# A change to a kernel

A Trainium2 kernel in raw Bass. Each change is traced through the code before it is run; then its result is given, and at the end why.

## The inputs

From the reference program:

~~~python
D_MODEL = 1024
BATCH = 1
SEQ = 1024
DEPTH = 1
HEAD_DIM = 64
SWA_Q_HEADS = 8
SWA_KV_HEADS = 2
SWA_GROUP = SWA_Q_HEADS // SWA_KV_HEADS
WINDOW = 128
SWA_BLOCK = 128
DIFF_HEADS = 4
DIFF_QBLOCK = 128
ROPE_THETA = 10000.0
N_EXPERTS = 32
TOP_K = 4
D_FF = D_MODEL
SWIGLU_LIMIT = 7.0
SWIGLU_ALPHA = 1.702
MOE_BLOCK = 128
RMS_EPS = 1e-5
SWA_Q_W = SWA_Q_HEADS * HEAD_DIM
SWA_KV_W = SWA_KV_HEADS * HEAD_DIM
DIFF_QK_W = DIFF_HEADS * 2 * HEAD_DIM
DIFF_V_W = DIFF_HEADS * 2 * HEAD_DIM
IN_SPLITS = (SWA_Q_W, SWA_KV_W, SWA_KV_W, DIFF_QK_W, DIFF_QK_W, DIFF_V_W, D_MODEL, D_MODEL)
IN_WIDTH = sum(IN_SPLITS)
kernel_name = "hybrid_swa_sink_diffattn_gated_moe"
_drawn_inputs = setup_inputs
def setup_inputs(seed: int = 0) -> dict:
    key = jax.random.key(seed)
    ks = jax.random.split(key, 22)
    n = lambda k, shape, s: jax.random.normal(k, shape, jnp.float32) * s
    L, D, E, F = DEPTH, D_MODEL, N_EXPERTS, D_FF
    return {
        "x": n(ks[0], (BATCH, SEQ, D), 1.0),
        "attn_norm_g": 1.0 + n(ks[1], (L, D), 0.01),
        "w_in": n(ks[2], (L, D, IN_WIDTH), D ** -0.5),
        "b_in": n(ks[3], (L, IN_WIDTH), 0.02),
        "swa_sinks": n(ks[4], (L, SWA_Q_HEADS), 0.5),
        "diff_lambda_q1": n(ks[5], (L, HEAD_DIM), 0.1),
        "diff_lambda_k1": n(ks[6], (L, HEAD_DIM), 0.1),
        "diff_lambda_q2": n(ks[7], (L, HEAD_DIM), 0.1),
        "diff_lambda_k2": n(ks[8], (L, HEAD_DIM), 0.1),
        "diff_subln_g": 1.0 + n(ks[9], (L, 2 * HEAD_DIM), 0.01),
        "w_swa_out": n(ks[10], (L, SWA_Q_W, D), SWA_Q_W ** -0.5),
        "w_diff_out": n(ks[11], (L, DIFF_V_W, D), DIFF_V_W ** -0.5),
        "w_o": n(ks[12], (L, D, D), D ** -0.5),
        "ffn_norm_g": 1.0 + n(ks[13], (L, D), 0.01),
        "router_w": n(ks[14], (L, D, E), D ** -0.5),
        "router_b": n(ks[15], (L, E), 0.01),
        "w1": n(ks[16], (L, E, D, 2 * F), D ** -0.5),
        "b1": n(ks[17], (L, E, 2 * F), 0.01),
        "w2": n(ks[18], (L, E, F, D), F ** -0.5),
        "b2": n(ks[19], (L, E, D), 0.01),
        "final_norm_g": 1.0 + n(ks[20], (D,), 0.01),
    }
def setup_inputs(seed=0):
    import zlib
    import numpy as np
    out = dict(_drawn_inputs(seed))
    spreads = {}
    factors = {'swa_sinks': 7.391,
     'diff_lambda_q1': 29.08,
     'diff_subln_g': 7.894,
     'b1': 8.0,
     'b2': 46.537,
     'final_norm_g': 200.0,
     'ffn_norm_g': 2.922,
     'router_b': 8.872}
    for name, (base, spread) in spreads.items():
        noise = np.random.default_rng([zlib.crc32(name.encode()), seed]).standard_normal(out[name].shape)
        drawn = base * np.exp(spread * noise) if base else spread * noise
        out[name] = __import__('jax').numpy.asarray(drawn.astype(out[name].dtype))
    for name, factor in factors.items():
        out[name] = (out[name] * factor).astype(out[name].dtype)
    return out
~~~

## The kernel

This version passes the check below. Parts that the changes do not touch are left out, as marked.

~~~python
import numpy as np
from contextlib import ExitStack
import concourse.bass as bass
from concourse import mybir
F32 = mybir.dt.float32
BF16 = mybir.dt.bfloat16
I32 = mybir.dt.int32
U32 = mybir.dt.uint32
ALU = mybir.AluOpType
ACT = mybir.ActivationFunctionType
AX = mybir.AxisListType
P = 128
D = 1024
S = 1024
NT = S // P
KD = D // P
HD = 64
SWA_HEADS, SWA_KV = 8, 2
DIFF_HEADS = 4
NEXP, TOPK = 32, 4
FF = 1024
EPS = 1e-5
ATT_SCALE = HD ** -0.5
LAM_INIT = 0.8 - 0.6
NEG = -1.0e30
C_QA, C_KA, C_VA, C_QB, C_KB, C_VB, C_GA, C_GB, C_END = 0, 512, 640, 768, 1280, 1792, 2304, 3328, 4352
# ... lines 27 to 34 stand in the diff
    causal = np.where(k <= q, 0.0, NEG).astype(np.float32)
    before = np.where(k > q, 0.0, NEG).astype(np.float32)
    pos = np.arange(S, dtype=np.float32)
    inv = np.float32(10000.0) ** (-np.arange(0, HD, 2, dtype=np.float32) / np.float32(HD))
    ang = (pos[:, None] * inv[None, :].astype(np.float32)).astype(np.float32)
    c, s = np.cos(ang).astype(np.float32), np.sin(ang).astype(np.float32)
    cos = np.concatenate([c, c], 1).reshape(NT, P, HD).transpose(1, 0, 2).reshape(P, NT * HD)
    sin = np.concatenate([-s, s], 1).reshape(NT, P, HD).transpose(1, 0, 2).reshape(P, NT * HD)
# ... lines 43 to 48 stand in the diff
        return list(range(i + 1))
    return [i - 1, i] if i else [0]
def program(nc, a):
    with ExitStack() as kept:
# ... lines 53 to 59 stand in the diff
    tabs, rope = shape_constants()
    tabs_d = nc.inline_tensor(tabs, name="masks_table").ap()
    rope_d = nc.inline_tensor(rope, name="rope_table").ap()
    ctx = ExitStack()
    with ctx:
        def sb(name, shape, dt=F32):
            return ctx.enter_context(nc.sbuf_tensor(name, shape, dt))
        def sem(name):
            return ctx.enter_context(nc.semaphore(name))
        pair = [ctx.enter_context(nc.psum_tensor(f"pair{i}", [P, 1024], F32)) for i in range(2)]
        bank = [pair[i // 2][:, 512 * (i % 2):512 * (i % 2 + 1)] for i in range(4)]
        bank += [ctx.enter_context(nc.psum_tensor(f"bank{i}", [P, 512], F32))[:, :] for i in range(4, 8)]
        ident, causal, band = tabs_s[:, 0:P], tabs_s[:, 2 * P:3 * P], tabs_s[:, P:3 * P]
        small = sb("small", [P, 256])
        eps_c = small[:, 0:1]
        ss1, rms1, rstd1 = small[:, 8:16], small[:, 16:24], small[:, 24:32]
        lam_s, lam_e, neg_lam = small[:, 32:34], small[:, 34:36], small[:, 36:37]
        mx, nm, lsum, rinv = small[:, 40:44], small[:, 44:48], small[:, 48:52], small[:, 52:60]
        sink_e, coef = small[:, 60:64], small[:, 64:66]
# ... lines 79 to 86 stand in the diff
        cos_s = early[:, D + NCAT:D + NCAT + NT * HD].rearrange("p (t d) -> p t d", t=NT)
        sin_s = early[:, D + NCAT + NT * HD:].rearrange("p (t d) -> p t d", t=NT)
        reg_qa = sb("reg_qa", [P, 4096])
        reg_qb = sb("reg_qb", [P, 4096])
        reg_ka = sb("reg_ka", [P, 2048])
        reg_p = reg_r[:, 0:8192]
        reg_w = reg_r[:, 8192:16384]
        reg_kv = reg_r[:, 16384:]
        reg_g = sb("reg_g", [P, 2048])
        hT = reg_h[:, :].rearrange("p (k n) -> p k n", k=KD)
        x2 = reg_h[:, :].rearrange("p (t n) -> p t n", t=NT)
        qaT = reg_qa[:, :].rearrange("p (j n) -> p j n", j=4)
        qbT = reg_qb[:, :].rearrange("p (j n) -> p j n", j=4)
        kaT = reg_ka[:, 0:1024]
        va = reg_ka[:, 1024:2048].rearrange("p (t e) -> p t e", t=NT)
        kbT = reg_kv[:, 0:4096].rearrange("p (j n) -> p j n", j=4)
# ... lines 103 to 109 stand in the diff
        hn = [reg_p[:, 2048 + i * 1024:2048 + (i + 1) * 1024] for i in range(2)]
        junk = reg_p[:, 4096:5120]
# ... lines 112 to 114 left out
        probs = [[reg_p[:, (2 * b + c) * 1024:(2 * b + c + 1) * 1024] for c in range(2)] for b in range(2)]
        pT = [reg_p[:, 4096 + b * 1024:4096 + (b + 1) * 1024] for b in range(2)]
# ... lines 117 to 122 stand in the diff
        rms_ready = sem("rms_ready")
        h_ready = sem("h_ready")
        h_turned = sem("h_turned")
        hT_act, hT_dve = sem("hT_act"), sem("hT_dve")
        w_in_s = [sem("w_in0"), sem("w_in1")]
        proj_done, proj_taken = sem("proj_done"), sem("proj_taken")
# ... lines 129 to 142 stand in the diff
        NPROJ = len(CHUNKS) * NT
        block = ctx.enter_context(nc.Block())
        @block.sync
        def _(sp):
            sp.dma_start(xin[0], x_d[0]).then_inc(x_in[0], 16)
            sp.dma_start(g1_b, a["attn_norm_g"][0].partition_broadcast(P)).then_inc(first_in, 16)
            sp.dma_start(tabs_s[:, :], tabs_d).then_inc(first_in, 16)
            sp.dma_start(xin[1], x_d[1]).then_inc(x_in[1], 16)
            def load_chunk(c):
                at, n = CHUNKS[c]
                if c >= 2:
                    sp.wait_ge(proj_done, NT * (c - 1))
                sp.dma_start(wch[c % 2][:, 0:8 * n].rearrange("p (k n) -> p k n", k=KD),
                             w_in_d[:, :, at:at + n]).then_inc(w_in_s[c % 2], 16)
            load_chunk(0)
            for t in range(2, NT):
                sp.wait_ge(h_ready, t - 1)
                sp.dma_start(xin[t % 2], x_d[t]).then_inc(x_in[t % 2], 16)
                if t == 3:
                    sp.dma_start(early[:, D + NCAT:], rope_d).then_inc(rope_in, 16)
                    sp.dma_start(bias_b, a["b_in"][0, 0:NCAT].partition_broadcast(P)).then_inc(rope_in, 16)
# ... lines 164 to 170 stand in the diff
                    sp.dma_start(gate_bias[:, 4 * n:4 * n + 4],
                                 a["b_in"][0, C_GA + 512 * n:C_GA + 512 * (n + 1)].rearrange("(k p) -> p k", p=P)).then_inc(late_in, 16)
# ... lines 173 to 200 stand in the diff
                act.wait_ge(x_in[t % 2], 16 * (t // 2 + 1))
                act.activation(junk, xin[t % 2], ACT.Square, accum_out=ss1[:, t:t + 1])
                act.drain()
                act.activation(rms1[:, t:t + 1], ss1[:, t:t + 1], ACT.Sqrt, bias=eps_c, scale=1.0 / D).then_inc(rms_ready, 1)
            def store_h(t):
                act.wait_ge(h_turned, 2 * t + 1)
                act.activation(hT[:, 0:4, t * P:(t + 1) * P], bank[4 + 2 * (t % 2)][:, :].rearrange("p (k n) -> p k n", k=4),
                               ACT.Copy).then_inc(hT_act, 1)
            act.wait_ge(lam_dot, 1)
            def store_qk(n):
# ... lines 211 to 216 left out
                else:
                    dst = {0: qaT, 2: qbT, 3: kbT}[c]
                    act.activation(dst[:, :, blk], b[:, :].rearrange("p (j n) -> p j n", j=4), ACT.Copy).then_inc(qk_stored, 1)
# ... lines 220 to 229 left out
            act.activation(lam_e, lam_s, ACT.Exp).then_inc(lam_exp, 1)
            def exps(u):
                kind, i, j = UNITS[u]
                n = len(keys_of(UNITS[u])) * P
# ... lines 234 to 273 stand in the diff
            def norm(t):
                dve.wait_ge(rms_ready, t + 1)
                dve.reciprocal(rstd1[:, t:t + 1], rms1[:, t:t + 1])
# ... lines 277 to 279 left out
                dve.scalar_tensor_tensor(out=hn[t % 2], in0=xin[t % 2], scalar=rstd1[:, t:t + 1], in1=g1_b,
                                         op0=ALU.mult, op1=ALU.mult).then_inc(h_ready, 1)
# ... lines 282 to 285 left out
            def bias_and_rope(n):
                c, t = divmod(n, NT)
                at, w = CHUNKS[c]
# ... lines 289 to 319 left out
                else:
                    dve.tensor_tensor(o[:, 0:w], x[:, 0:w], r[:, 0:w], ALU.add).then_inc(rope_ready, 1)
# ... lines 322 to 331 left out
            dve.wait_ge(late_in, N_LATE)
            for n in range(2):
                dve.tensor_tensor_reduce(junk_o[:, n * HD:(n + 1) * HD], lamv[:, 2 * n * HD:(2 * n + 1) * HD],
# ... lines 335 to 379 stand in the diff
                                         op0=ALU.mult, op1=ALU.mult)
                dve.drain()
                pr = probs[u % 2]
                dve.scalar_tensor_tensor(out=pr[0][:, 0:n], in0=pr[1][:, 0:n], scalar=coef[:, 0:1], in1=pr[0][:, 0:n],
                                         op0=ALU.mult, op1=ALU.add).then_inc(mix_ready, 1)
# ... lines 385 to 435 stand in the diff
                    dve.wait_ge(gate_sig, 2 * m + br + 1)
                    dve.wait_ge(y_ready, 2 * m + br + 1)
                    g = sg[m % 2][br]
                    ins = dve.tensor_tensor(g, g, bank[2 + br + 2 * (m % 2)], ALU.mult)
                dve.drain()
                dve.tensor_tensor(mixT[:, d, half * 512:(half + 1) * 512], sg[m % 2][0], sg[m % 2][1], ALU.add).then_inc(mix_done, 1)
        @block.tensor
        def _(pe):
            pe.wait_ge(first_in, N_FIRST)
            def turn_h(t):
                pe.wait_ge(h_ready, t + 1)
                for half in range(2):
                    if t >= 2:
                        pe.wait_ge(hT_act if half == 0 else hT_dve, t - 1)
# ... lines 450 to 453 left out
            def project(n):
# ... lines 455 to 463 left out
                wv = wch[c % 2][:, 0:8 * w].rearrange("p (k n) -> p k n", k=KD)
# ... lines 465 to 486 left out
            turn_rope(NPROJ - 1)
            def scores(u):
# ... lines 489 to 542 stand in the diff
                if u < NU:
                    scores(u)
                if u >= 2:
# ... lines 546 to 589 stand in the diff
NPAD = 168
NBLOCKS = S * TOPK // QB + NEXP
# ... lines 592 to 594 left out
FG = FF // NG
# ... lines 596 to 619 left out
def expert_half(nc, a, tabs_s, reg_h, reg_r, x_back):
# ... lines 621 to 625 left out
    ident = tabs_s[:, 0:P]
# ... lines 627 to 631 left out
    with ExitStack() as ctx:
        def sb(name, shape, dt=F32):
            return ctx.enter_context(nc.sbuf_tensor(name, shape, dt))
        def sem(name):
            return ctx.enter_context(nc.semaphore(name))
        bank = [ctx.enter_context(nc.psum_tensor(f"xbank{i}", [P, 512], F32)) for i in range(8)]
        x2 = reg_h[:, :].rearrange("p (t n) -> p t n", t=NT)
        mixT = reg_r[:, 8192:16384].rearrange("p (k n) -> p k n", k=KD)
# ... lines 640 to 657 left out
        tok = sb("tok", [P, 65], I32)
# ... lines 659 to 681 left out
        gl, ul, sg = (stage[:, 2 * D + n * FG:2 * D + (n + 1) * FG] for n in range(3))
# ... lines 683 to 733 left out
        block = ctx.enter_context(nc.Block())
# ... lines 735 to 805 left out
        def _(pool):
            pool.dma_start(bcs[:, :], bc_d).then_inc(order_in, 16)
            pool.wait_ge(const_in, 32)
            pool.wait_ge(tab_in, 16)
            for t in range(NT):
                pool.wait_ge(place_ready, t + 1)
                for k in range(TOPK):
                    at = t * TOPK + k
                    pool.indirect_dma_start(out=tab_d, out_offset=bass.IndirectOffsetOnAxis(ap=posi[:, at:at + 1].bitcast(U32), axis=0),
                                            in_=pay[:, t, k, :], in_offset=None).then_inc(tab_out, 16)
            def gather(n, b, half, reused):
                pool.wait_ge(idx_in[b], half * 64 + 64)
                if reused:
                    pool.wait_ge(xT_ready, n - 1)
                pool.tensor_tensor(idxg[b][:, :], idxa[:, bass.ds(n, 1), 0], group, ALU.add).then_inc(idxg_ready, 1)
                pool.wait_ge(idxg_ready, n + 1)
                pool.sem_inc(gather_go, 1)
                pool.indirect_dma_start(out=xg[b], out_offset=None, in_=xn_parts,
                                        in_offset=bass.IndirectOffsetOnAxis(ap=idxg[b][:, :].bitcast(U32), axis=0)).then_inc(xg_in[b], 16)
            def scatter(n, b):
                pool.wait_ge(y_taken, n + 3)
                pool.wait_ge(rows_added, n * 16 + 32)
                pool.tensor_tensor(idxs[b][:, :], idxa[:, bass.ds(n, 1), 0], group, ALU.add).then_inc(idxs_ready, 1)
                pool.wait_ge(idxs_ready, n + 1)
                pool.sem_inc(scatter_go, 1)
                pool.indirect_dma_start(out=acc_parts, out_offset=bass.IndirectOffsetOnAxis(ap=idxs[b][:, :].bitcast(U32), axis=0),
                                        in_=yrow[b], in_offset=None, compute_op=ALU.add).then_inc(rows_added, 16)
            for n in range(2):
                pool.dma_start(spare[:, 8 + n:9 + n], fcs[0:1, n:n + 1]).then_inc(rows_added, 16)
            pool.wait_ge(zero_out, 32)
            pool.wait_ge(acc_out, 16 * NT)
            for n in range(2):
                pool.wait_ge(xn_out[n], 16 * NT // 2)
            gather(0, 0, 0, False)
            gather(1, 1, 0, False)
            gather(2, 0, 1, True)
            n_iters = block_iters(pool)
            with pool.Fori(0, PAIRS) as i:
                with pool.If(i < n_iters):
                    gather(i * 2 + 3, 1, i + 1, True)
                    scatter(i * 2, 0)
                    gather(i * 2 + 4, 0, i + 2, True)
                    scatter(i * 2 + 1, 1)
            scatter(n_iters * 2, 0)
            pool.wait_ge(xg_in[0], n_iters * 16 + 32)
            pool.wait_ge(xg_in[1], n_iters * 16 + 16)
        @block.scalar
        def _(act):
# ... lines 854 to 866 left out
            for t in range(NT + 4):
                if t >= 4:
                    act.wait_ge(top_ready, t - 3)
                    act.activation(ex[:, t - 4, :], top[:, t - 4, 0:TOPK], ACT.Exp, bias=ntop[:, t - 4:t - 3],
                                   accum_out=exs[:, t - 4:t - 3]).then_inc(ex_ready, 1)
# ... lines 872 to 914 left out
        def _(dve):
# ... lines 916 to 918 left out
            def split_bias(whole, left, parts):
# ... lines 920 to 925 left out
                dve.drain()
                dve.tensor_tensor(whole[64:96, :], left[64:96, :], parts[64:96, :], ALU.subtract)
# ... lines 928 to 935 stand in the diff
                    dve.tensor_tensor(v, v, bank[2 + half][:, :], ALU.add).then_inc(x2_done, 1)
            def norm(t):
# ... lines 938 to 941 left out
                dve.reciprocal(rstd2[:, t:t + 1], rms2[:, t:t + 1])
# ... lines 943 to 1203 left out
~~~

## The check

Each version is built for the chip and then run in the instruction-level simulator with its race detector on. The run must end, and the outputs must be finite and agree with the reference within bounds. A version can fail by a data race, a semaphore race, a deadlock, NaN or inf, wrong values, a read of memory that it has not written, or a refusal by the build. The simulator fills memory that was never written with NaN and refuses most reads of bytes that still belong to an earlier tile.

## Change 1, to the kernel above

~~~diff
--- before.py
+++ after.py
@@ -27,8 +27,10 @@
 NCAT = C_GA
 CHUNKS = [(C_QA, 512), (C_KA, 256), (C_QB, 512), (C_KB, 512), (C_VB, 512)]
 TURNED_CHUNKS = 4
-UNITS = [(kind, i, j) for i in range(NT) for j in range(4) for kind in ("swa", "diff")]
+UNITS = [(kind, i, j) for i in range(NT) for kind, j in [("swa", 0)] + [("diff", j) for j in range(4)]]
 NU = len(UNITS)
+AHEAD = 4
+FILLS = [2] * 15 + [2, 2, 2, 1, 1] * 2 + [2, 2, 1, 1, 1] + [2, 1, 1, 1, 1] + [1, 1, 1, 1, 1]
 def shape_constants():
     q, k = np.arange(P)[:, None], np.arange(P)[None, :]
     ident = np.eye(P, dtype=np.float32)
@@ -43,6 +45,18 @@
     return np.ascontiguousarray(np.concatenate([ident, before, causal], 1)), np.ascontiguousarray(np.concatenate([cos, sin], 1))
 def units_before(kind, u):
     return sum(1 for x in UNITS[:u] if x[0] == kind)
+def exps_before(u):
+    return 2 * u + units_before("swa", u)
+def low_turns(u):
+    return u + units_before("swa", u)
+def high_turns(u):
+    return sum((2 if i else 0) if kind == "swa" else (1 if i > 3 else 0) for kind, i, _ in UNITS[:u])
+SLABS = [(d, 0) for d in range(AHEAD)] + [(d, 1) for d in range(AHEAD)] + [(d, br) for d in range(AHEAD, KD) for br in range(2)]
+SLOT_OF = [(n + 2, 1) if n < 2 else (n, 2) if n < 4 else (n % 4, n // 4 + (1 if n % 4 > 1 else 0)) for n in range(len(SLABS))]
+def gates_of(m):
+    return [1] if m // 2 < AHEAD else [0, 1]
+def gates_before(m, br):
+    return sum(len(gates_of(x)) for x in range(m)) + gates_of(m).index(br)
 def keys_of(unit):
     kind, i, _ = unit
     if kind == "diff":
@@ -53,7 +67,7 @@
         tabs_s = kept.enter_context(nc.sbuf_tensor("tabs_s", [P, 3 * P], F32))
         reg_h = kept.enter_context(nc.sbuf_tensor("reg_h", [P, 8192], F32))
         reg_r = kept.enter_context(nc.sbuf_tensor("reg_r", [P, 3 * 8192], F32))
-        x_back = kept.enter_context(nc.semaphore("x_back"))
+        x_back = [kept.enter_context(nc.semaphore(f"x_back{t}")) for t in range(NT)]
         attention_half(nc, a, tabs_s, reg_h, reg_r, x_back)
         expert_half(nc, a, tabs_s, reg_h, reg_r, x_back)
 def attention_half(nc, a, tabs_s, reg_h, reg_r, x_back):
@@ -79,8 +93,10 @@
         ssb, rmsb, rstdb = small[:, 72:104], small[:, 104:136], small[:, 136:168]
         sinks, neg_sinks = small[:, 168:176], small[:, 176:184]
         gate_bias = small[:, 184:200]
+        mx8, nm8, ls8 = small[:, 200:208], small[:, 208:216], small[:, 216:224]
+        se8, sk8, r8 = small[:, 224:232], small[:, 232:240], small[:, 240:248]
+        sub_c = small[:, 248:249]
         lamv = sb("lamv", [P, 4 * HD])
-        subln = sb("subln", [P, 2 * HD])
         early = sb("early", [P, D + NCAT + 2 * NT * HD])
         g1_b = early[:, 0:D]
         bias_b = early[:, D:D + NCAT]
@@ -103,7 +119,6 @@
         vb = reg_kv[:, 4096:8192].rearrange("p (t e) -> p t e", t=NT)
         wo_s = reg_kv.rearrange("p (k n) -> p k n", k=KD)
         wch = [reg_w[:, i * 4096:(i + 1) * 4096] for i in range(2)]
-        oan = reg_w[:, 0:4096].rearrange("p (t j e) -> p t j e", t=NT, j=4)
         obn = reg_w[:, 4096:8192].rearrange("p (t j e) -> p t j e", t=NT, j=4)
         mixT = reg_w.rearrange("p (k n) -> p k n", k=KD)
         xin = [reg_p[:, i * 1024:(i + 1) * 1024] for i in range(2)]
@@ -117,6 +132,9 @@
         junk_o = reg_p[:, 6144:6144 + P]
         w_sd = reg_p.rearrange("p (a j n) -> p a j n", a=2, j=4)
         ring = [reg_ka[:, 0:1024], reg_ka[:, 1024:2048], reg_g[:, 0:1024], reg_g[:, 1024:2048]]
+        pT_s = [early[:, c * 1024:(c + 1) * 1024] for c in range(2)]
+        diag = [early[:, 2048 + c * 512:2048 + (c + 1) * 512].rearrange("p (j q) -> p j q", j=4) for c in range(2)]
+        junk_q = early[:, 3072:3072 + P]
         sg = [[early[:, (2 * b + c) * 512:(2 * b + c + 1) * 512] for c in range(2)] for b in range(2)]
         first_in, rope_in, late_in = sem("first_in"), sem("rope_in"), sem("late_in")
         x_in = [sem("x_in0"), sem("x_in1")]
@@ -129,14 +147,18 @@
         rope_ready, rope_turned, qk_stored = sem("rope_ready"), sem("rope_turned"), sem("qk_stored")
         lam_dot, lam_exp = sem("lam_dot"), sem("lam_exp")
         score_ready, max_ready, exp_ready = sem("score_ready"), sem("max_ready"), sem("exp_ready")
-        mix_ready, p_turned = sem("mix_ready"), sem("p_turned")
+        sinks_ready, r_ready, diag_ready = sem("sinks_ready"), sem("r_ready"), sem("diag_ready")
+        mix_ready, low_turned, high_turned = sem("mix_ready"), sem("low_turned"), sem("high_turned")
         pT_act, pT_dve = sem("pT_act"), sem("pT_dve")
         pv_ready, o_taken = sem("pv_ready"), sem("o_taken")
-        subln_rms, subln_done = sem("subln_rms"), sem("subln_done")
-        o_turned, oaT_ready, obT_ready = sem("o_turned"), sem("oaT_ready"), sem("obT_ready")
+        fill_done, fill_taken = sem("fill_done"), sem("fill_taken")
+        subln_rms, scale_ready = sem("subln_rms"), sem("scale_ready")
+        o_turned, obT_ready = sem("o_turned"), sem("obT_ready")
         wsd_in, wo_in = sem("wsd_in"), sem("wo_in")
         gw_in = [sem(f"gw_in{i}") for i in range(4)]
         gate_ready, gate_sig, y_ready, mix_done = sem("gate_ready"), sem("gate_sig"), sem("y_ready"), sem("mix_done")
+        def gate_bank(m, br):
+            return bank[br + 6 * (m % 2)]
         x_d = a["x"][0].rearrange("(t p) n -> t p n", p=P)
         w_in_d = a["w_in"][0].rearrange("(k p) n -> p k n", p=P)
         N_FIRST, N_ROPE, N_LATE = 2 * 16, 2 * 16, 10 * 16
@@ -164,7 +186,8 @@
             load_chunk(1)
             for n, name in enumerate(("diff_lambda_q1", "diff_lambda_k1", "diff_lambda_q2", "diff_lambda_k2")):
                 sp.dma_start(lamv[:, n * HD:(n + 1) * HD], a[name][0].partition_broadcast(P)).then_inc(late_in, 16)
-            sp.dma_start(subln[:, :], a["diff_subln_g"][0].partition_broadcast(P)).then_inc(late_in, 16)
+            with nc.allow_non_contiguous_dma(reason="128 gains, one for a partition"):
+                sp.dma_start(sub_c, a["diff_subln_g"][0].rearrange("(p o) -> p o", o=1)).then_inc(late_in, 16)
             sp.dma_start(sinks, a["swa_sinks"][0].partition_broadcast(P)).then_inc(late_in, 16)
             with nc.allow_non_contiguous_dma(reason="2048 gate biases, one for a partition"):
                 for n in range(4):
@@ -173,28 +196,54 @@
             for c in range(2, len(CHUNKS)):
                 load_chunk(c)
             w_ga_gb = [a["w_in"][0, :, at:at + D].rearrange("(k p) n -> p k n", p=P) for at in (C_GA, C_GB)]
+            def load_gate(n):
+                d, br = SLABS[n]
+                slot, _ = SLOT_OF[n]
+                sp.dma_start(ring[slot].rearrange("p (k n) -> p k n", k=KD),
+                             w_ga_gb[br][:, :, d * P:(d + 1) * P]).then_inc(gw_in[slot], 16)
+            load_gate(0)
+            load_gate(1)
+            for n in (2, 3):
+                sp.wait_ge(fill_done, 2 * (n - 1))
+                load_gate(n)
+            sp.wait_ge(pv_ready, UNITS.index(("swa", NT - 1, 0)) + 1)
+            load_gate(4)
+            load_gate(5)
+            for n in (6, 7):
+                sp.wait_ge(fill_done, 2 * (n - 3))
+                load_gate(n)
+            w_swa = a["w_swa_out"][0].rearrange("(g j d) n -> g d j n", g=2, j=4)
             sp.wait_ge(pv_ready, NU)
-            def load_gate(g):
-                if g >= 4:
-                    d, br = (g - 4) // 2, g % 2
-                    sp.wait_ge(gate_ready, 4 * d + 3 + br)
-                d, br = g // 2, g % 2
-                sp.dma_start(ring[g % 4].rearrange("p (k n) -> p k n", k=KD),
-                             w_ga_gb[br][:, :, d * P:(d + 1) * P]).then_inc(gw_in[g % 4], 16)
-            for g in range(2):
-                load_gate(g)
-            w_swa = a["w_swa_out"][0].rearrange("(g j d) n -> g d j n", g=2, j=4)
-            sp.wait_ge(o_taken, NU)
             for g in range(2):
                 sp.dma_start(w_sd[64 * g:64 * g + 64, 0, :, :], w_swa[g]).then_inc(wsd_in, 16)
             sp.dma_start(w_sd[:, 1, :, :], a["w_diff_out"][0].rearrange("(j p) n -> p j n", p=P)).then_inc(wsd_in, 16)
-            for g in range(2, 4):
-                load_gate(g)
             sp.dma_start(wo_s, a["w_o"][0].rearrange("(k p) n -> p k n", p=P)).then_inc(wo_in, 16)
-            for g in range(4, 2 * KD):
-                load_gate(g)
-            sp.wait_ge(gate_ready, 4 * KD)
-            sp.dma_start(x2, a["x"][0].rearrange("(t p) n -> p t n", p=P)).then_inc(x_back, 16)
+            for n in range(8, len(SLABS)):
+                d, br = SLABS[n - 4]
+                sp.wait_ge(gate_ready, gates_before(2 * d + 1, br) + 1)
+                load_gate(n)
+            sp.wait_ge(gate_ready, gates_before(2 * KD - 1, 1) + 1)
+            for t in range(NT):
+                sp.dma_start(x2[:, t, :], x_d[t]).then_inc(x_back[t], 16)
+        @block.gpsimd
+        def _(pool):
+            filled = [sum(FILLS[:u + 1]) // KD for u in range(NU)]
+            taken = 0
+            for u in range(NU):
+                kind, i, j = UNITS[u]
+                if kind == "swa":
+                    pool.wait_ge(r_ready, i + 1)
+                    if i:
+                        pool.wait_ge(low_turned, low_turns(u))
+                        pool.wait_ge(high_turned, high_turns(u))
+                    for c in range(2):
+                        pool.tensor_tensor(diag[c], ident.unsqueeze(1).to_broadcast([P, 4, P]),
+                                           r8[:, 4 * c:4 * c + 4].unsqueeze(2).to_broadcast([P, 4, P]), ALU.mult).then_inc(diag_ready, 1)
+                while taken < filled[u]:
+                    d, half = divmod(taken, 2)
+                    taken += 1
+                    pool.wait_ge(fill_done, taken)
+                    pool.tensor_copy(mixT[:, d, half * 512:(half + 1) * 512], bank[7]).then_inc(fill_taken, 1)
         @block.scalar
         def _(act):
             def norm_rms(t):
@@ -234,40 +283,70 @@
                 for c in range(2):
                     act.wait_ge(max_ready, 2 * u + c + 1)
                     if c == 0 and u >= 2:
-                        act.wait_ge(p_turned, 2 * (u - 1))
-                    s = 2 * (u % 2) + c
-                    act.activation(probs[u % 2][c][:, 0:n], pair[c][:, 0:n], ACT.Exp, bias=nm[:, s:s + 1],
-                                   scale=ATT_SCALE, accum_out=lsum[:, s:s + 1]).then_inc(exp_ready, 1)
+                        act.wait_ge(low_turned, low_turns(u - 1))
+                        act.wait_ge(high_turned, high_turns(u - 1))
                     if kind == "swa":
-                        head = j + 4 * c
-                        act.activation(sink_e[:, s:s + 1], sinks[:, head:head + 1], ACT.Exp, bias=nm[:, s:s + 1]).then_inc(exp_ready, 1)
+                        for h in range(4):
+                            at = 4 * c + h
+                            ins = act.activation(probs[u % 2][c][:, h * n:(h + 1) * n], pair[c][:, h * n:(h + 1) * n], ACT.Exp,
+                                                 bias=nm8[:, at:at + 1], scale=ATT_SCALE, accum_out=ls8[:, at:at + 1])
+                        ins.then_inc(exp_ready, 1)
+                    else:
+                        s = 2 * (u % 2) + c
+                        act.activation(probs[u % 2][c][:, 0:n], pair[c][:, 0:n], ACT.Exp, bias=nm[:, s:s + 1],
+                                       scale=ATT_SCALE, accum_out=lsum[:, s:s + 1]).then_inc(exp_ready, 1)
+                if kind == "swa":
+                    act.wait_ge(sinks_ready, i + 1)
+                    act.activation(se8, sk8, ACT.Exp).then_inc(exp_ready, 1)
             def store_p(u):
-                kind = UNITS[u][0]
-                n = len(keys_of(UNITS[u])) * P * (2 if kind == "swa" else 1)
-                act.wait_ge(p_turned, 2 * u + 1)
+                kind, i, j = UNITS[u]
+                if kind == "swa":
+                    for c in range(2):
+                        act.wait_ge(low_turned, low_turns(u) + c + 1)
+                        act.activation(pT_s[c][:, 0:512], bank[4][:, :], ACT.Copy).then_inc(pT_act, 1)
+                    return
+                w = min(len(keys_of(UNITS[u])) * P, 512)
+                act.wait_ge(low_turned, low_turns(u) + 1)
                 if u >= 2:
                     act.wait_ge(pv_ready, u - 1)
-                w = min(n, 512)
                 act.activation(pT[u % 2][:, 0:w], bank[4][:, 0:w], ACT.Copy).then_inc(pT_act, 1)
+            def finish(u):
+                kind, i, j = UNITS[u]
+                act.wait_ge(pv_ready, u + 1)
+                if kind == "swa":
+                    act.activation(qaT[:, :, i * P:(i + 1) * P], bank[6][:, :].rearrange("p (j q) -> p j q", j=4),
+                                   ACT.Copy).then_inc(o_taken, 1)
+                    return
+                r = rinv[:, 2 * (u % 4):2 * (u % 4) + 1]
+                act.activation(junk_q, bank[6][:, 0:P], ACT.Square, scale=r, accum_out=ssb[:, 4 * i + j:4 * i + j + 1])
+                act.activation(obn[:, i, j, :], bank[6][:, 0:P], ACT.Copy, scale=r).then_inc(o_taken, 1)
             act.wait_ge(late_in, N_LATE)
-            for u in range(NU + 1):
+            for u in range(NU + 2):
                 if u < NU:
                     exps(u)
-                if u >= 1:
+                if 1 <= u <= NU:
                     store_p(u - 1)
-            act.wait_ge(o_taken, NU)
+                if u >= 2:
+                    finish(u - 2)
+            act.drain()
             act.activation(rmsb, ssb, ACT.Sqrt, bias=eps_c, scale=1.0 / (2 * HD)).then_inc(subln_rms, 1)
             for i in range(NT):
-                act.wait_ge(o_turned, 2 * i + 1)
-                act.activation(qaT[:, :, i * P:(i + 1) * P], bank[2 * (i % 2)][:, :].rearrange("p (j n) -> p j n", j=4),
-                               ACT.Copy).then_inc(oaT_ready, 1)
-            for s in range(4 * KD):
-                d, br = s // 4, s % 2
-                act.wait_ge(gate_ready, s + 1)
-                if s >= 4:
-                    act.wait_ge(mix_done, s // 2 - 1)
-                act.activation(sg[(s // 2) % 2][br], bank[br][:, :], ACT.Sigmoid,
-                               bias=gate_bias[:, 8 * br + d:8 * br + d + 1]).then_inc(gate_sig, 1)
+                act.wait_ge(o_turned, i + 1)
+                act.activation(qbT[:, :, i * P:(i + 1) * P], bank[4 + i % 2].rearrange("p (j q) -> p j q", j=4),
+                               ACT.Copy, scale=sub_c).then_inc(obT_ready, 1)
+            for m in range(2 * KD):
+                d, half = m // 2, m % 2
+                for br in range(2):
+                    if br in gates_of(m):
+                        act.wait_ge(gate_ready, gates_before(m, br) + 1)
+                        src = gate_bank(m, br)
+                    else:
+                        act.wait_ge(fill_taken, m + 1)
+                        src = mixT[:, d, half * 512:(half + 1) * 512]
+                    if m >= 2:
+                        act.wait_ge(mix_done, m - 1)
+                    act.activation(sg[m % 2][br], src, ACT.Sigmoid,
+                                   bias=gate_bias[:, 8 * br + d:8 * br + d + 1]).then_inc(gate_sig, 1)
         @block.vector
         def _(dve):
             dve.memset(eps_c, EPS).then_inc(lam_dot, 1)
@@ -335,45 +414,51 @@
                                          lamv[:, (2 * n + 1) * HD:(2 * n + 2) * HD], 1.0, 0.0, ALU.mult, ALU.add,
                                          lam_s[:, n:n + 1]).then_inc(lam_dot, 1)
             dve.tensor_scalar(neg_sinks, sinks, -1.0, None, ALU.mult)
-            dve.tensor_scalar(subln[:, :], subln[:, :], 1.0 - LAM_INIT, None, ALU.mult)
+            dve.tensor_scalar(sub_c, sub_c, 1.0 - LAM_INIT, None, ALU.mult)
             dve.wait_ge(lam_exp, 1)
             dve.tensor_tensor(neg_lam, lam_e[:, 1:2], lam_e[:, 0:1], ALU.subtract)
             dve.drain()
             dve.tensor_scalar(neg_lam, neg_lam, -LAM_INIT, None, ALU.add)
             def maxima(u):
                 kind, i, j = UNITS[u]
-                keys = keys_of(UNITS[u])
+                n = len(keys_of(UNITS[u])) * P
                 for c in range(2):
+                    dve.wait_ge(score_ready, 2 * u + c + 1)
+                    if kind == "swa":
+                        for h in range(4):
+                            v = pair[c][:, h * n:(h + 1) * n]
+                            dve.tensor_tensor_reduce(v, v, band if n > P else causal, 1.0, NEG, ALU.add, ALU.max,
+                                                     mx8[:, 4 * c + h:4 * c + h + 1])
+                        dve.drain()
+                        dve.scalar_tensor_tensor(out=nm8[:, 4 * c:4 * c + 4], in0=mx8[:, 4 * c:4 * c + 4], scalar=-ATT_SCALE,
+                                                 in1=neg_sinks[:, 4 * c:4 * c + 4], op0=ALU.mult, op1=ALU.min).then_inc(max_ready, 1)
+                        continue
                     s = 2 * (u % 2) + c
-                    dve.wait_ge(score_ready, 2 * u + c + 1)
-                    n = len(keys) * P
-                    masked = 2 * P if kind == "swa" and i else P
-                    v = pair[c][:, n - masked:n]
-                    dve.tensor_tensor_reduce(v, v, band if masked > P else causal, 1.0, NEG, ALU.add, ALU.max, mx[:, s:s + 1])
-                    if n > masked:
-                        dve.tensor_reduce(coef[:, c:c + 1], pair[c][:, 0:n - masked], AX.X, ALU.max)
+                    v = pair[c][:, n - P:n]
+                    dve.tensor_tensor_reduce(v, v, causal, 1.0, NEG, ALU.add, ALU.max, mx[:, s:s + 1])
+                    if n > P:
+                        dve.tensor_reduce(coef[:, c:c + 1], pair[c][:, 0:n - P], AX.X, ALU.max)
                     dve.drain()
-                    if kind == "swa":
-                        head = j + 4 * c
-                        dve.tensor_scalar(nm[:, s:s + 1], mx[:, s:s + 1], -ATT_SCALE, neg_sinks[:, head:head + 1],
-                                          ALU.mult, ALU.min).then_inc(max_ready, 1)
-                    elif n > masked:
+                    if n > P:
                         dve.tensor_scalar(nm[:, s:s + 1], mx[:, s:s + 1], coef[:, c:c + 1], -ATT_SCALE, ALU.max, ALU.mult).then_inc(max_ready, 1)
                     else:
                         dve.tensor_scalar(nm[:, s:s + 1], mx[:, s:s + 1], -ATT_SCALE, None, ALU.mult).then_inc(max_ready, 1)
-            def exp_count(u):
-                return 2 * u + 2 * units_before("swa", u)
+                if kind == "swa":
+                    dve.drain()
+                    dve.tensor_tensor(sk8, sinks, nm8, ALU.add).then_inc(sinks_ready, 1)
             def mix(u):
                 kind, i, j = UNITS[u]
                 n = len(keys_of(UNITS[u])) * P
-                dve.wait_ge(exp_ready, exp_count(u + 1))
+                dve.wait_ge(exp_ready, exps_before(u + 1))
+                if kind == "swa":
+                    dve.tensor_tensor(ls8, ls8, se8, ALU.add)
+                    dve.drain()
+                    if i:
+                        dve.wait_ge(diag_ready, 2 * i)
+                    dve.reciprocal(r8, ls8).then_inc(r_ready, 1)
+                    return
                 s = 2 * (u % 2)
                 r = rinv[:, 2 * (u % 4):2 * (u % 4) + 2]
-                if kind == "swa":
-                    dve.tensor_tensor(lsum[:, s:s + 2], lsum[:, s:s + 2], sink_e[:, s:s + 2], ALU.add)
-                    dve.drain()
-                    dve.reciprocal(r, lsum[:, s:s + 2]).then_inc(mix_ready, 1)
-                    return
                 dve.reciprocal(r, lsum[:, s:s + 2])
                 dve.drain()
                 dve.scalar_tensor_tensor(out=coef[:, 0:1], in0=lsum[:, s:s + 1], scalar=neg_lam, in1=r[:, 1:2],
@@ -385,51 +470,30 @@
             def store_p(u):
                 kind, i, j = UNITS[u]
                 n = len(keys_of(UNITS[u])) * P
-                if kind == "swa" or n <= 512:
-                    return
-                dve.wait_ge(p_turned, 2 * u + 2)
-                if u >= 2:
-                    dve.wait_ge(pv_ready, u - 1)
-                dve.tensor_copy(pT[u % 2][:, 512:n], bank[5][:, 0:n - 512]).then_inc(pT_dve, 1)
-            def finish(u):
-                kind, i, j = UNITS[u]
-                dve.wait_ge(pv_ready, u + 1)
-                r = rinv[:, 2 * (u % 4):2 * (u % 4) + 2]
-                o = bank[6 + u % 2]
-                if kind == "swa":
+                if kind == "swa" and i:
                     for c in range(2):
-                        ins = dve.tensor_scalar(oan[:, i, j, c * HD:(c + 1) * HD], o[:, c * HD:(c + 1) * HD], r[:, c:c + 1], None, ALU.mult)
-                    ins.then_inc(o_taken, 1)
-                else:
-                    dve.tensor_scalar(obn[:, i, j, :], o[:, 0:P], r[:, 0:1], None, ALU.mult)
-                    dve.drain()
-                    dve.tensor_tensor_reduce(junk_o, obn[:, i, j, :], obn[:, i, j, :], 1.0, 0.0, ALU.mult, ALU.add,
-                                             ssb[:, 4 * i + j:4 * i + j + 1]).then_inc(o_taken, 1)
-            for u in range(NU + 2):
+                        dve.wait_ge(high_turned, high_turns(u) + c + 1)
+                        dve.tensor_copy(pT_s[c][:, 512:1024], bank[5][:, :]).then_inc(pT_dve, 1)
+                elif kind == "diff" and n > 512:
+                    dve.wait_ge(high_turned, high_turns(u) + 1)
+                    if u >= 2:
+                        dve.wait_ge(pv_ready, u - 1)
+                    dve.tensor_copy(pT[u % 2][:, 512:n], bank[5][:, 0:n - 512]).then_inc(pT_dve, 1)
+            for u in range(NU + 1):
                 if 1 <= u <= NU:
                     mix(u - 1)
                 if u < NU:
                     maxima(u)
                 if 1 <= u <= NU:
                     store_p(u - 1)
-                if u >= 2:
-                    finish(u - 2)
             dve.wait_ge(subln_rms, 1)
             dve.reciprocal(rstdb, rmsb)
             dve.drain()
             for i in range(NT):
-                o = obn[:, i, :, :]
-                dve.tensor_tensor(o, o, rstdb[:, 4 * i:4 * i + 4].unsqueeze(2).to_broadcast([P, 4, P]), ALU.mult)
-                dve.drain()
-                dve.tensor_tensor(o, o, subln[:, :].unsqueeze(1).to_broadcast([P, 4, P]), ALU.mult).then_inc(subln_done, 1)
-                if i >= 1:
-                    dve.wait_ge(o_turned, 2 * i)
-                    dve.tensor_copy(qbT[:, :, (i - 1) * P:i * P],
-                                    bank[1 + 2 * ((i - 1) % 2)][:, :].rearrange("p (j n) -> p j n", j=4)).then_inc(obT_ready, 1)
-            i = NT
-            dve.wait_ge(o_turned, 2 * i)
-            dve.tensor_copy(qbT[:, :, (i - 1) * P:i * P],
-                            bank[1 + 2 * ((i - 1) % 2)][:, :].rearrange("p (j n) -> p j n", j=4)).then_inc(obT_ready, 1)
+                if i >= 2:
+                    dve.wait_ge(o_turned, i - 1)
+                dve.tensor_tensor(diag[i % 2], ident.unsqueeze(1).to_broadcast([P, 4, P]),
+                                  rstdb[:, 4 * i:4 * i + 4].unsqueeze(2).to_broadcast([P, 4, P]), ALU.mult).then_inc(scale_ready, 1)
             for m in range(2 * KD):
                 d, half = m // 2, m % 2
                 for br in range(2):
@@ -489,54 +553,106 @@
                 kind, i, j = UNITS[u]
                 keys = keys_of(UNITS[u])
                 k0, n = keys[0] * P, len(keys) * P
+                if kind == "swa":
+                    for c in range(2):
+                        if u >= 1:
+                            pe.wait_ge(exp_ready, exps_before(u - 1) + c + 1)
+                    for h in range(4):
+                        for c in range(2):
+                            ins = pe.matmul(pair[c][:, h * n:(h + 1) * n], qaT[64 * c:64 * c + 64, h, i * P:(i + 1) * P],
+                                            kaT[64 * c:64 * c + 64, k0:k0 + n], start=True, stop=True)
+                            if h == 3:
+                                ins.then_inc(score_ready, 1)
+                    return
                 for c in range(2):
                     if u >= 1:
-                        sinks_too = UNITS[u - 1][0] == "swa"
-                        pe.wait_ge(exp_ready, 2 * (u - 1) + 2 * units_before("swa", u - 1) + (1 if c == 0 else 3 if sinks_too else 2))
-                    q = (qaT if kind == "swa" else qbT)[64 * c:64 * c + 64, j, i * P:(i + 1) * P]
-                    kk = (kaT[64 * c:64 * c + 64, :] if kind == "swa" else kbT[64 * c:64 * c + 64, j, :])
+                        pe.wait_ge(exp_ready, exps_before(u - 1) + c + 1)
                     for h in range(0, n, 512):
                         w = min(512, n - h)
-                        ins = pe.matmul(pair[c][:, h:h + w], q, kk[:, k0 + h:k0 + h + w], start=True, stop=True)
+                        ins = pe.matmul(pair[c][:, h:h + w], qbT[64 * c:64 * c + 64, j, i * P:(i + 1) * P],
+                                        kbT[64 * c:64 * c + 64, j, k0 + h:k0 + h + w], start=True, stop=True)
                     ins.then_inc(score_ready, 1)
             def turn_p(u):
                 kind, i, j = UNITS[u]
                 n = len(keys_of(UNITS[u]))
-                pe.wait_ge(mix_ready, u + 1)
                 if u >= 1:
-                    pe.wait_ge(pT_act, u)
-                    done = sum(1 for x in UNITS[:u] if x[0] == "diff" and len(keys_of(x)) > 4)
-                    if done:
-                        pe.wait_ge(pT_dve, done)
-                tiles = [(c, m) for c in range(2) for m in range(n)] if kind == "swa" else [(0, m) for m in range(n)]
-                for at, (c, m) in enumerate(tiles):
-                    ins = pe.transpose(bank[4 + at // 4][:, (at % 4) * P:(at % 4 + 1) * P],
-                                       probs[u % 2][c][:, m * P:(m + 1) * P], ident)
-                    if at == len(tiles) - 1:
-                        ins.then_inc(p_turned, 1 if at > 3 else 2)
-                    elif at == 3:
-                        ins.then_inc(p_turned, 1)
+                    pe.wait_ge(pT_act, low_turns(u))
+                    if high_turns(u):
+                        pe.wait_ge(pT_dve, high_turns(u))
+                if kind == "swa":
+                    for c in range(2):
+                        pe.wait_ge(diag_ready, 2 * i + c + 1)
+                        if c:
+                            pe.wait_ge(pT_act, low_turns(u) + 1)
+                            if i:
+                                pe.wait_ge(pT_dve, high_turns(u) + 1)
+                        for m in range(n):
+                            for h in range(4):
+                                ins = pe.matmul(bank[4 + m][:, h * P:(h + 1) * P],
+                                                probs[u % 2][c][:, (h * n + m) * P:(h * n + m + 1) * P], diag[c][:, h, :],
+                                                start=True, stop=True)
+                            ins.then_inc(low_turned if m == 0 else high_turned, 1)
+                    return
+                pe.wait_ge(mix_ready, u + 1 - units_before("swa", u + 1))
+                for m in range(n):
+                    ins = pe.transpose(bank[4 + m // 4][:, (m % 4) * P:(m % 4 + 1) * P],
+                                       probs[u % 2][0][:, m * P:(m + 1) * P], ident)
+                    if m == min(n, 4) - 1:
+                        ins.then_inc(low_turned, 1)
+                    elif m == n - 1:
+                        ins.then_inc(high_turned, 1)
             def product(u):
                 kind, i, j = UNITS[u]
                 keys = keys_of(UNITS[u])
-                pe.wait_ge(pT_act, u + 1)
-                done = sum(1 for x in UNITS[:u + 1] if x[0] == "diff" and len(keys_of(x)) > 4)
-                if done:
-                    pe.wait_ge(pT_dve, done)
-                if u >= 2:
-                    pe.wait_ge(o_taken, u - 1)
-                o = bank[6 + u % 2]
+                pe.wait_ge(pT_act, low_turns(u + 1))
+                if high_turns(u + 1):
+                    pe.wait_ge(pT_dve, high_turns(u + 1))
+                if u >= 1:
+                    pe.wait_ge(o_taken, u)
                 if kind == "swa":
-                    for c in range(2):
-                        for m, kt in enumerate(keys):
-                            at = c * len(keys) + m
-                            ins = pe.matmul(o[:, c * HD:(c + 1) * HD], pT[u % 2][:, at * P:(at + 1) * P],
-                                            va[:, kt, c * HD:(c + 1) * HD], start=(m == 0), stop=(m == len(keys) - 1))
+                    for m, kt in enumerate(keys):
+                        for c in range(2):
+                            ins = pe.matmul(bank[6][64 * c:64 * c + 64, :], va[:, kt, c * HD:(c + 1) * HD],
+                                            pT_s[c][:, m * 512:(m + 1) * 512], start=(m == 0), stop=(m == len(keys) - 1))
                 else:
                     for m, kt in enumerate(keys):
-                        ins = pe.matmul(o[:, 0:P], pT[u % 2][:, m * P:(m + 1) * P], vb[:, kt, j * P:(j + 1) * P],
+                        ins = pe.matmul(bank[6][:, 0:P], pT[u % 2][:, m * P:(m + 1) * P], vb[:, kt, j * P:(j + 1) * P],
                                         start=(m == 0), stop=(m == len(keys) - 1))
                 ins.then_inc(pv_ready, 1)
+            def fill(at, n):
+                for x in range(at, at + n):
+                    g, k = divmod(x, KD)
+                    d, half = divmod(g, 2)
+                    slot, use = SLOT_OF[d]
+                    if k == 0:
+                        pe.wait_ge(gw_in[slot], 16 * use)
+                        if g:
+                            pe.wait_ge(fill_taken, g)
+                    ins = pe.matmul(bank[7], ring[slot].rearrange("p (k n) -> p k n", k=KD)[:, k, :],
+                                    hT[:, k, half * 512:(half + 1) * 512], start=(k == 0), stop=(k == KD - 1))
+                    if k == KD - 1:
+                        ins.then_inc(fill_done, 1)
+            def gates(m):
+                d, half = m // 2, m % 2
+                for br in gates_of(m):
+                    slot, use = SLOT_OF[SLABS.index((d, br))]
+                    pe.wait_ge(gw_in[slot], 16 * use)
+                    if m >= 2:
+                        pe.wait_ge(gate_sig, 2 * (m - 2) + br + 1)
+                    for k in range(KD):
+                        ins = pe.matmul(gate_bank(m, br), ring[slot].rearrange("p (k n) -> p k n", k=KD)[:, k, :],
+                                        hT[:, k, half * 512:(half + 1) * 512], start=(k == 0), stop=(k == KD - 1))
+                    ins.then_inc(gate_ready, 1)
+            def branches(m):
+                d, half = m // 2, m % 2
+                for br in range(2):
+                    if m >= 2:
+                        pe.wait_ge(mix_done, m - 1)
+                    oT = (qaT, qbT)[br]
+                    for j in range(4):
+                        ins = pe.matmul(bank[2 + br + 2 * (m % 2)], w_sd[:, br, j, d * P:(d + 1) * P],
+                                        oT[:, j, half * 512:(half + 1) * 512], start=(j == 0), stop=(j == 3))
+                    ins.then_inc(y_ready, 1)
             pe.wait_ge(qk_stored, TURNED_CHUNKS * NT)
             pe.wait_ge(proj_taken, NPROJ)
             for u in range(NU + 2):
@@ -546,44 +662,25 @@
                     product(u - 2)
                 if 1 <= u <= NU:
                     turn_p(u - 1)
+                if u < NU:
+                    fill(sum(FILLS[:u]), FILLS[u])
+            gates(0)
+            pe.wait_ge(o_taken, NU)
             for i in range(NT):
-                if i >= 2:
-                    pe.wait_ge(oaT_ready, i - 1)
-                else:
-                    pe.wait_ge(o_taken, NU)
-                for j in range(4):
-                    ins = pe.transpose(bank[2 * (i % 2)][:, j * P:(j + 1) * P], oan[:, i, j, :], ident)
-                ins.then_inc(o_turned, 1)
-                pe.wait_ge(subln_done, i + 1)
+                pe.wait_ge(scale_ready, i + 1)
                 if i >= 2:
                     pe.wait_ge(obT_ready, i - 1)
                 for j in range(4):
-                    ins = pe.transpose(bank[1 + 2 * (i % 2)][:, j * P:(j + 1) * P], obn[:, i, j, :], ident)
+                    ins = pe.matmul(bank[4 + i % 2][:, j * P:(j + 1) * P], obn[:, i, j, :], diag[i % 2][:, j, :], start=True, stop=True)
                 ins.then_inc(o_turned, 1)
+            pe.wait_ge(fill_taken, 2 * AHEAD)
+            gates(1)
             pe.wait_ge(wsd_in, 48)
-            pe.wait_ge(oaT_ready, NT)
             pe.wait_ge(obT_ready, NT)
             for m in range(2 * KD):
-                d, half = m // 2, m % 2
-                tok = slice(half * 512, (half + 1) * 512)
-                for br in range(2):
-                    g = 2 * d + br
-                    if half == 0:
-                        pe.wait_ge(gw_in[g % 4], 16 * (g // 4 + 1))
-                    if m >= 1:
-                        pe.wait_ge(gate_sig, 2 * m + br - 1)
-                    wv = ring[g % 4].rearrange("p (k n) -> p k n", k=KD)
-                    for k in range(KD):
-                        ins = pe.matmul(bank[br][:, :], wv[:, k, :], hT[:, k, tok], start=(k == 0), stop=(k == KD - 1))
-                    ins.then_inc(gate_ready, 1)
-                for br in range(2):
-                    if m >= 2:
-                        pe.wait_ge(mix_done, m - 1)
-                    oT = (qaT, qbT)[br]
-                    for j in range(4):
-                        ins = pe.matmul(bank[2 + br + 2 * (m % 2)], w_sd[:, br, j, d * P:(d + 1) * P], oT[:, j, tok],
-                                        start=(j == 0), stop=(j == 3))
-                    ins.then_inc(y_ready, 1)
+                if m + 2 < 2 * KD:
+                    gates(m + 2)
+                branches(m)
             pe.wait_ge(wo_in, 16)
 QB = 32
 NG = P // QB
@@ -928,8 +1025,7 @@
                 dve.drain()
                 return dve.tensor_copy(parts[64:96, :], whole[64:96, :])
             def residual(t):
-                if t == 0:
-                    dve.wait_ge(x_back, 16)
+                dve.wait_ge(x_back[t], 16)
                 for half in range(2):
                     v = x2[:, t, half * 512:(half + 1) * 512]
                     dve.wait_ge(o_proj, 2 * t + half + 1)
~~~

### Trace

1. The diff, in order:
- `UNITS` becomes one "swa" plus four "diff" per tile (40 units). `FILLS`, count helpers, `SLABS`, `SLOT_OF`, `gates_of` and `gates_before` are new.
- `x_back` becomes eight semaphores, and `residual` waits on its own.
- `small` gains `mx8`..`r8` and `sub_c`. `oan` and `subln` go; `pT_s`, `diag` and `junk_q` enter `early`.
- Semaphores are renamed or added.
- SP loads gate slabs early into `ring`; gpsimd builds `diag` and empties bank 7.
- ACT, DVE and PE move to batched swa, bank 6 products, `fill`, `gates` and `branches`.

2. Fill counts. `FILLS` has 15+10+5+5+5 = 40 entries with sum 30+16+7+6+5 = 64, which is eight groups of `KD`=8. These are the 2*`AHEAD` halves. The final `fill_taken` wait of 8 is reachable.

3. Columns and space. In `small`, `mx8` starts at 200 and `sub_c` is 248:249, inside 256 and clear of `gate_bias` 184:200. `early` has 1024+2304+1024 = 4352 columns; `junk_q` ends at 3200. `oan` and `subln` release their uses, so storage does not grow.

4. Do the swa scores clear `pair` safely? `exps_before(u-1)+c+1` counts two increments per unit plus one per earlier swa. For u=1 the waits are 1 and 2, the two increments of unit 0's c=0 and c=1. With n=256 the columns `h*n:(h+1)*n` never straddle a 512-column bank. The c halves use different banks, as the Trainium skill's PSUM page asks of different row tiles. Scores close.

5. Can the softmax chain be overtaken? DVE writes `nm8`, then ACT writes `ls8` and `se8`; `mix` waits for `exps_before(u+1)`, three increments for a swa. Pool reads `r8` after `r_ready`, and the next reciprocal waits `diag_ready` at `2*i`. At i=1 that is both products of i=0. Pool waits for earlier turns before overwriting `diag`. Closed by those waits.

6. Turned probabilities. For swa i=0 there are two low turns and no high; for i=1 two of each. Before c=1 the PE waits `pT_act` and, for i>0, `pT_dve`. `pT_s` of the previous swa was read by a product issued before this turn, and PE matmuls complete in program order. `high_turns` counts diff only for i>3, matching n>512. Bank 4 and 5 counts agree.

7. Does bank 6 deadlock? At PE trip u, `product(u-2)` needs `o_taken` of u-2, from `finish(u-3)` in ACT trip u-1. That trip needs `scores(u-1)`, `turn_p(u-2)` and `product(u-3)`, all issued in PE trip u-1. No cycle. The swa product writes partitions 0–63 and 64–127, separate quadrants, so its two interleaved starts clear different zero regions. `finish` writes the `qaT` block whose scores are already complete.

8. Does the fill queue hang? At u=3 the sum is 8, so pool takes group 0 there; PE's trip 4 waits `fill_taken` 1. Pool at u=5 first waits `r_ready` 2, from `mix(5)`, which needs scores and exps that trip 6's fill does not precede. It closes.

9. Gate slots: who writes each slab, and does its reader wait for that load? `SLOT_OF = [(n + 2, 1) if n < 2 else (n, 2) if n < 4 else (n % 4, n // 4 + (1 if n % 4 > 1 else 0)) ...]`. Values are:
- n=0 → (2,1), n=1 → (3,1), n=2 → (2,2), n=3 → (3,2).
- n=4 → (0,1), n=5 → (1,1), n=8 → (0,2).
- n=6 → (2, 1+1) = (2,2), n=7 → (3,2), n=10 → (2,3), n=14 → (2,4).
Actual loads into slot 2 are 0, 2, 6, 10, 14, so load 6 is the third and load 10 the fourth. Slots 0 and 1 count right; slots 2 and 3 are one short from n=6 on.

10. Does some other wait cover slab 6? It is (2,1), read by `gates(4)` and `gates(5)`, waiting `gw_in[2]` >= 32. Loads 0 and 2 already brought 32, and `fill` at d=2 waited for that. Load 6 is issued after `fill_done` 6 and takes the semaphore from 32 to 48. Before `gates(4)` the PE waits `gate_sig`, `wsd_in` 48, `obT_ready` and `fill_taken`. `wsd_in` counts other DMAs issued later by SP; the Trainium skill's DMA page says completion is not FIFO per issuing engine, but also that an increment lands only after that SDMA engine's earlier writes, and these DMAs run on all 16 engines, as load 6 does. So the wait for `wsd_in` 48 orders the write of `ring[2]` before this read, though the wait on `gw_in[2]` does not.

11. The same question for load 10. SP issues it after `gate_ready` reaches the gate of slab 6's second half. `gates(10)` waits `gw_in[2]` >= 48, which load 6 alone can supply, while load 10 needs 64. PE may read the old slab or a half-written one. Slot 3 (slabs 7, 11, 15) repeats it. Only increments of one slot's loads are involved, and each load is issued after the previous one was consumed or at least landed for loads 0, 2, 6; the thresholds are met by determinate loads, merely the wrong ones. The fault is in data order, in `ring`.

12. Gate banks. `gates(0)` uses bank 1 after `turn_p(39)` waited for `mix_ready`, hence exps. `gates(1)` uses bank 7 after `fill_taken` 8. Bank reuse waits `gate_sig`. `mixT` fill groups are read by ACT before DVE overwrites them, through `gate_sig`. Closed.

13. Loads 0 and 1 go into `reg_g` right after the last chunk load; earlier users of `reg_g`, if any, lie in left-out lines. `x_back[t]` gets 16 per tile and `residual` waits 16; hT's last gate is waited for first. Closed apart from `reg_g`.

14. Weighing: the unordered DMA write against the PE weight read in slots 2 and 3 stands on every schedule as a missing order, from slabs 10 and 11 on. The detector should meet it at `gates(10)`, before outputs are compared. No earlier deadlock or refusal was found. The forecast is a data race.

Verdict before the run: it fails with a data race (chance of passing: 5 in 100).

### Result

The version was refused by the build.

~~~text
ValueError: I-137 (InstTensorCopy): ins[0], tensor 'bank7', is in PSUM, which the Pool engine (nc.gpsimd) cannot read or write, and the compiler refuses it. Issue this instruction on nc.vector or nc.scalar, or give it a tensor in SBUF
  line 1297, in kernel: program(nc, args)
  line 71, in program: attention_half(nc, a, tabs_s, reg_h, reg_r, x_back)
  line 228, in attention_half: @block.gpsimd
  line 246, in _: pool.tensor_copy(mixT[:, d, half * 512:(half + 1) * 512], bank[7]).then_inc(fill_taken, 1)
~~~

## Trying a fix

The message refuses the `pool.tensor_copy` into `mixT` because its input, `bank7`, is in PSUM, which the Pool engine cannot access; the PSUM page of the Trainium skill says the same. The change put this emptying of `bank[7]` in the new gpsimd block; it is the only printed Pool instruction with a PSUM operand. A repair has to supply the eight copies and their `fill_taken` increments from VectorE or ScalarE. VectorE suits: at the end of its trip u everything it waits on was issued before or in PE trip u, and ScalarE already carries the exponentials. Separately, steps 9 to 11 hold: slot 2 is loaded with slabs 0, 2, 6, so slab 6 is use 3, while `SLOT_OF` gives 2. The addend for slots 2 and 3 must be 2.

~~~diff
--- before.py
+++ after.py
@@ -53,5 +53,5 @@
     return sum((2 if i else 0) if kind == "swa" else (1 if i > 3 else 0) for kind, i, _ in UNITS[:u])
 SLABS = [(d, 0) for d in range(AHEAD)] + [(d, 1) for d in range(AHEAD)] + [(d, br) for d in range(AHEAD, KD) for br in range(2)]
-SLOT_OF = [(n + 2, 1) if n < 2 else (n, 2) if n < 4 else (n % 4, n // 4 + (1 if n % 4 > 1 else 0)) for n in range(len(SLABS))]
+SLOT_OF = [(n + 2, 1) if n < 2 else (n, 2) if n < 4 else (n % 4, n // 4 + (2 if n % 4 > 1 else 0)) for n in range(len(SLABS))]
 def gates_of(m):
     return [1] if m // 2 < AHEAD else [0, 1]
@@ -228,6 +228,4 @@
         @block.gpsimd
         def _(pool):
-            filled = [sum(FILLS[:u + 1]) // KD for u in range(NU)]
-            taken = 0
             for u in range(NU):
                 kind, i, j = UNITS[u]
@@ -240,9 +238,4 @@
                         pool.tensor_tensor(diag[c], ident.unsqueeze(1).to_broadcast([P, 4, P]),
                                            r8[:, 4 * c:4 * c + 4].unsqueeze(2).to_broadcast([P, 4, P]), ALU.mult).then_inc(diag_ready, 1)
-                while taken < filled[u]:
-                    d, half = divmod(taken, 2)
-                    taken += 1
-                    pool.wait_ge(fill_done, taken)
-                    pool.tensor_copy(mixT[:, d, half * 512:(half + 1) * 512], bank[7]).then_inc(fill_taken, 1)
         @block.scalar
         def _(act):
@@ -487,4 +480,8 @@
                 if 1 <= u <= NU:
                     store_p(u - 1)
+                for g in range(sum(FILLS[:u]) // KD, sum(FILLS[:u + 1]) // KD):
+                    d, half = divmod(g, 2)
+                    dve.wait_ge(fill_done, g + 1)
+                    dve.tensor_copy(mixT[:, d, half * 512:(half + 1) * 512], bank[7]).then_inc(fill_taken, 1)
             dve.wait_ge(subln_rms, 1)
             dve.reciprocal(rstdb, rmsb)
~~~

No Pool instruction then touches PSUM. VectorE makes eight copies, each after its `fill_done`, and a wait for a group finished in PE trip u follows only scores, products and turns issued earlier, so no cycle appears. `fill_taken` still reaches 8. Slabs 6, 10 and 14 wait for 48, 64 and 80, which their loads supply. What remains is the early load into `reg_g`, whose other users likely lie in left-out lines, and numeric or ordering faults that the refusal hid. Chance of passing: 82 in 100.

The patched version failed with a data race.

~~~text
RaceCondition: Single-core race (core 0)
WRITE(small) without proper synchronization with prior op READ(small) which is DVE instruction #301, but this WRITE is only synchronized with DVE instructions through #300.
Prior Instruction I-1466 : DVE TensorScalarPtr out=[dt.float32@reg_r_set:[[24576, 128], [1, 256]]] in=[dt.float32@reg_r_set+1024:[[24576, 128], [1, 256]], dt.float32@small_set+64:[[256, 128], [1, 1]], dt.float32@reg_r_set:[[24576, 128], [1, 256]]] op0=AluOpType.mult reverse0=False op1=AluOpType.add reverse1=False apply_transpose=False is_tensor_scalar_addr=False is_scalar_tensor_tensor=True is_tensor_tensor_scan=False negate_second_output=False  update:S[mix_ready]++1
Current Instruction I-1469 : DVE TensorReduce out=[dt.float32@small_set+64:[[256, 128], [1, 1]]] in=[dt.float32@pair0_set:[[1024, 128], [1, 128]]] op=AluOpType.max axis=AxisListType.X 
~~~

### A second try, on top of the first

The build now accepts the kernel, so the Pool fault is gone and a fault that it hid shows. Instruction I-1466 is the last instruction of `mix` for a diff unit: it reads `small+64`, which is `coef[:, 0:1]`, and increments `mix_ready`. Instruction I-1469 is the `dve.tensor_reduce` of the next unit's `maxima`, with c=0 and n=256, which writes that column with no drain after the read. Before the change swa and diff units alternated: a swa `maxima` wrote no `coef` and a swa `mix` read none. The new `UNITS` puts four diff units in a row. One repair is to finish the read before the write. A `dve.drain()` in front of the reduction does so; for c=1 the drain after c=0's reductions already stands between.

~~~diff
--- before.py
+++ after.py
@@ -431,4 +431,5 @@
                     dve.tensor_tensor_reduce(v, v, causal, 1.0, NEG, ALU.add, ALU.max, mx[:, s:s + 1])
                     if n > P:
+                        dve.drain()
                         dve.tensor_reduce(coef[:, c:c + 1], pair[c][:, 0:n - P], AX.X, ALU.max)
                     dve.drain()
~~~

Every reduction into `coef` now follows a drain, so the read in the preceding `mix` is complete. The drain moves no semaphore, so it adds no deadlock and no count. Other reused columns, such as `mx`, `rinv`, `mx8` and `ls8`, have drains or waits between their uses. The run stopped in the second tile, so the tail, the early load into `reg_g` and the numbers are still unproved, which keeps some doubt. Chance of passing: 80 in 100.

The patched version passed the check.

The run confirms the move of the copies to VectorE, the new slot counts and the drain together; no run tested the slot counts alone, and the patched version was not run on a chip. The patch cures the fault for the check. It gives up Pool's emptying of `bank[7]`, and its drain is not needed at c=1. "steps 9 to 11 hold" is too wide: step 11's clause that each load is issued after the previous one was consumed is false for load 14. No further place shows.

## Why change 1 failed

The deciding rule is one of access: GpSimd has neither a read nor a write path to PSUM, as the Trainium skill's PSUM page states. It applies to the instruction as it is created, so no semaphore can help. Before the change the printed code had no gate partial for Pool to empty: ScalarE applied the sigmoid straight from `bank[br]`. The fills brought in the copy.

The runs showed a second fault. Its rule, as the check applies it, is that a VectorE instruction that overwrites a column needs a drain or a wait after an earlier VectorE instruction's read of it; program order alone is not accepted. `coef` serves both `mix` and the diff `maxima`. The old alternation of units protected it, because a swa unit came between two diff units and its `maxima` had a drain. With the diff units in a row, that drain was gone.

On a chip. The build refuses this version, so no program exists and nothing reaches a chip.

The trace in hindsight. Step 8 went wrong. It asked only "Does the fill queue hang?" and let "pool takes group 0 there" pass without checking that Pool may read its source, although step 1 had noted that gpsimd "empties bank 7". The `bank +=` line with `nc.psum_tensor` would have settled it before the run. Step 14's "No earlier deadlock or refusal was found" rested on that gap. Its expectation that the detector would meet the slot fault at `gates(10)` was wrong as well: the build refused first, and the race on `coef` in the second tile comes before any `gates` call.

Step 5 asked "Can the softmax chain be overtaken?" but followed only the swa columns. It did not ask what the new order of `UNITS` does to `coef`, which two neighbouring diff units now share.

Steps 9 and 10 recount the slots correctly, and step 11 does so for load 10. The resulting read of `ring` without the right wait was not seen in a run, because the refusal came first and the first try already changed `SLOT_OF`. One clause of step 11 does not hold: by step 11's own finding `gates(10)` does not wait for load 10 to land, so load 14 may be issued while load 10 is still in flight. The patched version does not have this gap: its `SLOT_OF` gives 3 for slab 6, 4 for slab 10 and 5 for slab 14.

To carry over. When a change hands a copy to `nc.gpsimd`, trace each operand to its allocation first: one that comes from `nc.psum_tensor` is refused by the build, whatever the semaphores around it do. When a change reorders units, check each scratch column that neighbouring units now share.
